# A change to a kernel

A Trainium2 kernel in raw Bass. Each change is traced through the code before it is run; then its result is given, and at the end why.

## The inputs

From the reference program:

~~~python
D_MODEL = 1024
BATCH = 1
SEQ = 2048
DEPTH = 1
DEC_BATCH = 8
DEC_SEQ = 8
PAST_LEN = 8192
PAGE_SIZE = 128
N_HEADS = 8
N_KV_HEADS = 2
HEAD_DIM = 64
GQA_GROUP = N_HEADS // N_KV_HEADS
N_IDX_HEADS = 8
D_IDX = 64
TOPK_MAX = 256
HGRN_HEADS = 4
HGRN_DK = 128
HGRN_DV = 128
HGRN_CHUNK = 64
NUM_BUCKETS = 32
MAX_EXACT = 16
MAX_DISTANCE = 128
ATTN_WIDTH = N_HEADS * HEAD_DIM
HGRN_WIDTH = HGRN_HEADS * HGRN_DV
MIX_WIDTH = ATTN_WIDTH + HGRN_WIDTH
D_FF = 4 * D_MODEL
QUERY_BLOCK = 128
EPS = 1e-6
kernel_name = "hymba_dsa_hgrn2_sandwich_step"
_drawn_inputs = setup_inputs
def setup_inputs(seed: int = 0) -> dict:
    key = jax.random.key(seed)
    ks = jax.random.split(key, 24)
    n_pages = PAST_LEN // PAGE_SIZE
    used = DEC_BATCH * n_pages
    n_phys = used + max(1, used // 4)
    proj = sum(_split_sizes())
    def nrm(k, shape, scale=1.0):
        return jax.random.normal(k, shape, dtype=jnp.float32) * scale
    def gain(k, shape):
        return 1.0 + nrm(k, shape, 0.02)
    page_table = jax.random.permutation(ks[0], n_phys)[:used].reshape(DEC_BATCH, n_pages).astype(jnp.int32)
    return {
        "x_prompt": nrm(ks[1], (BATCH, SEQ, D_MODEL)),
        "x_sample": nrm(ks[2], (DEC_BATCH, DEC_SEQ, D_MODEL)),
        "cache_k": nrm(ks[3], (DEPTH, n_phys, PAGE_SIZE, N_KV_HEADS, HEAD_DIM)),
        "cache_v": nrm(ks[4], (DEPTH, n_phys, PAGE_SIZE, N_KV_HEADS, HEAD_DIM)),
        "cache_idx_k": nrm(ks[5], (DEPTH, n_phys, PAGE_SIZE, D_IDX)),
        "state_hgrn": nrm(ks[6], (DEPTH, DEC_BATCH, HGRN_HEADS, HGRN_DK, HGRN_DV), 0.5),
        "page_table": page_table,
        "rel_bias": nrm(ks[7], (NUM_BUCKETS, N_HEADS), 0.5),
        "hgrn_lb_logits": nrm(ks[8], (DEPTH + 1, HGRN_HEADS * HGRN_DK)),
        "norm_pre_mix": gain(ks[9], (DEPTH, D_MODEL)),
        "norm_post_mix": gain(ks[10], (DEPTH, D_MODEL)),
        "norm_pre_mlp": gain(ks[11], (DEPTH, D_MODEL)),
        "norm_post_mlp": gain(ks[12], (DEPTH, D_MODEL)),
        "w_in": nrm(ks[13], (DEPTH, D_MODEL, proj), D_MODEL ** -0.5),
        "w_out": nrm(ks[14], (DEPTH, MIX_WIDTH, D_MODEL), MIX_WIDTH ** -0.5),
        "hgrn_out_norm": gain(ks[15], (DEPTH, HGRN_WIDTH)),
        "w_up": nrm(ks[16], (DEPTH, D_MODEL, D_FF), D_MODEL ** -0.5),
        "w_down": nrm(ks[17], (DEPTH, D_FF, D_MODEL), D_FF ** -0.5),
    }
def setup_inputs(seed=0):
    import zlib
    import numpy as np
    out = dict(_drawn_inputs(seed))
    spreads = {}
    factors = {'norm_post_mix': 10.737,
     'norm_pre_mlp': 37.81,
     'norm_post_mlp': 61.421,
     'hgrn_out_norm': 10.901,
     'rel_bias': 3.639,
     'cache_k': 3.232}
    for name, (base, spread) in spreads.items():
        noise = np.random.default_rng([zlib.crc32(name.encode()), seed]).standard_normal(out[name].shape)
        drawn = base * np.exp(spread * noise) if base else spread * noise
        out[name] = __import__('jax').numpy.asarray(drawn.astype(out[name].dtype))
    for name, factor in factors.items():
        out[name] = (out[name] * factor).astype(out[name].dtype)
    return out
~~~

## The kernel

This version passes the check below. Parts that the changes do not touch are left out, as marked.

~~~python
import math
from contextlib import ExitStack
import numpy as np
import concourse.bass as bass
from concourse import mybir
F32 = mybir.dt.float32
F32R = mybir.dt.float32r
BF16 = mybir.dt.bfloat16
I32 = mybir.dt.int32
ALU = mybir.AluOpType
ACT = mybir.ActivationFunctionType
AX = mybir.AxisListType
D = 1024
T = 2048
NS, TS = 8, 8
TA = T + NS * TS
P = 128
KD = D // P
HEADS, KVH, DH = 8, 2, 64
GROUP = HEADS // KVH
# ... lines 21 to 23 left out
PAST, PAGE = 8192, 128
# ... lines 25 to 28 left out
C_Q, C_K, C_V, C_QI, C_KI, C_WI, C_RQ, C_RF, C_RI, C_RG, PROJ = np.cumsum(
# ... lines 30 to 33 left out
SKEW = 3 * P
LEVELS = 7
LEAST_K = 1e-37
ST = 512
NST = T // ST
class Chain:
    def __init__(self, eng, sem, base=0):
        self.eng, self.sem, self.base, self.n = eng, sem, base, 0
# ... lines 42 to 45 left out
def memory(nc, ctx):
    def sb(name, shape, dt=F32):
        return ctx.enter_context(nc.sbuf_tensor(name, shape, dt))
    def ps(name, shape, dt=F32):
        return ctx.enter_context(nc.psum_tensor(name, shape, dt))
    def sem(name):
        return nc.alloc_semaphore(name)
    return sb, ps, sem
def own_semaphores(nc, stage, *args):
    with nc.cleanup_on_exit():
        stage(nc, *args)
def projections(nc, io, sc):
# ... lines 58 to 60 left out
    SR = NS * TS
# ... lines 62 to 67 left out
    with ExitStack() as ctx:
        sb, ps, sem = memory(nc, ctx)
# ... lines 70 to 73 left out
        ident = sb("identA", [P, P])
# ... lines 75 to 95 left out
        ident_in, gain_in, const_rdy = sem("a_ident"), sem("a_gain"), sem("a_const")
# ... lines 97 to 103 left out
        kv_rdy, g_mul, exf_done, q_rdy, rq_rdy, qi_rdy, v_rdy = (sem(f"a_{n}") for n in ("kv", "gmul", "exf", "q", "rq", "qi", "v"))
        freed_by = {"kv": kv_rdy, "rg": g_mul, "rf": exf_done, "q": q_rdy, "rq": rq_rdy, "qi": qi_rdy, "ri": v_rdy}
        expg_done, g_rdy, exr_done, r_rdy = sem("a_expg"), sem("a_grdy"), sem("a_exr"), sem("a_rrdy")
        f_rdy, ln_done, k_rdy, b_rdy = sem("a_f"), sem("a_ln"), sem("a_krdy"), sem("a_brdy")
# ... lines 108 to 135 left out
        with nc.Block() as block:
            @block.sync
            def _(sp):
                cols = io["w_in"][0].rearrange("(k p) c -> p k c", p=P)
                def load(g):
# ... lines 141 to 146 left out
                    elif kind == "q":
                        dst = raw[:, b, :].rearrange("p (k c n d) -> p k n c d", k=2, c=GROUP, n=KVH)
                        src = cols[:, own, C_Q:C_Q + ST].rearrange("p k (n c d) -> p k n c d", n=KVH, c=GROUP)
# ... lines 150 to 387 left out
            def _(dve):
# ... lines 389 to 462 left out
                def sample(p):
# ... lines 464 to 470 left out
                    if p == 15:
                        dve.wait_ge(exf_s, 1)
                        one_over(ex_f[:, :, :])
                        scale, shift = (lbt[:, n, :].rearrange("p (c o) -> p c o", o=1).to_broadcast([P, RH, SR]) for n in (3, 2))
# ... lines 475 to 658 left out
def recurrence_prompt(nc, io, sc, gidx, gkv, ahead):
    NCH = T // P
    ORDER = [6, 5, 0, 1, 2, 3, 4]
    SLOTS = LEVELS - 1
    SUBS = 2 * (LEVELS - 1)
    with ExitStack() as ctx:
        sb, ps, sem = memory(nc, ctx)
        qt, kt, bt = (sb(n, [P, 2, RH, P]) for n in ("r_q", "r_k", "r_b"))
        vt, gt = sb("r_v", [P, 2, RH, P]), sb("r_g", [P, 2, RH, P])
        ident = sb("identR", [P, P])
# ... lines 669 to 679 left out
        S = sb("state", [P, RH, P])
# ... lines 681 to 685 left out
        const_rdy = sem("r_const")
# ... lines 687 to 717 left out
        with nc.Block() as block:
            @block.sync
            def _(sp):
                sp.dma_start(ident[:, :], io["ident"]).then_inc(const_rdy, 16)
                sp.dma_start(lmask[:, :, :], io["levels_joined"]).then_inc(const_rdy, 16)
                def load(g, par):
                    for dst, src in ((bt, "rbT"), (qt, "rqT"), (kt, "rkT")):
                        sp.dma_start(dst[:, par, :, :],
                                     sc[src][:, :, bass.ds(g * P, P)].rearrange("h p t -> p h t")).then_inc(in_rdy[par], 16)
                    sp.dma_start(vt[:, par, :, :].rearrange("p h v -> p (h v)"),
                                 sc["ri"][bass.ds(g * P, P), :]).then_inc(in_rdy[par], 16)
                def load_gate(g, par):
                    sp.dma_start(gt[:, par, :, :].rearrange("p h v -> p (h v)"),
                                 sc["rg"][bass.ds(g * P, P), :]).then_inc(gate_rdy[par], 16)
# ... lines 732 to 742 left out
                sp.dma_start(kn[64:128, :, :], sc["kiT"][64:128, T:TA].rearrange("p (j t) -> p j t", j=NS)).then_inc(x_ld, 16)
# ... lines 744 to 767 left out
            def _(pool):
# ... lines 769 to 771 left out
                for n in range(4):
                    pool.indirect_dma_start(ahead["ki_rows"][:, n, :], None, io["cache_idx_k"][0].rearrange("a (c r) d -> (a c) (r d)", c=16),
                                            bass.IndirectOffsetOnAxis(ap=gidx[:, n, 0:1], axis=0)).then_inc(x_rows, 16)
# ... lines 775 to 791 left out
            def _(act):
# ... lines 793 to 801 left out
                def roots(g):
# ... lines 803 to 805 left out
                    act.activation(st[:, 3, :], st[:, 2, :], ACT.Exp, scale=-0.5).then_inc(rs_done, 1)
# ... lines 807 to 847 left out
            def _(dve):
# ... lines 849 to 861 left out
                dve.wait_ge(const_rdy, 32)
# ... lines 863 to 898 left out
                def body(g, j, par):
# ... lines 900 to 912 left out
                    for n in range(LEVELS):
                        dve.wait_ge(exp_done, LEVELS * g + n + 1)
                        _, x, _ = halves(X[:, ORDER[n], :], ORDER[n])
                        _, qs, _ = halves(flat(q), ORDER[n])
                        dve.tensor_tensor(x, x, qs, ALU.mult).then_inc(x_rdy, 1)
# ... lines 918 to 939 left out
            def _(pe):
                pe.wait_ge(const_rdy, 32)
# ... lines 942 to 986 left out
NT = T // P
FIRST = TOPK // P
SEARCHED = list(range(FIRST, NT))
NSRCH = len(SEARCHED)
WIDTH = [(i + 1) * P for i in range(NT)]
# ... lines 992 to 999 left out
        mine[who].append(i)
    return mine["dve"], mine["act"][0::2] + mine["act"][1::2]
# ... lines 1002 to 1007 stand in the diff
        bad_s = sb("badS", [P, NEWC], BF16)
        gidx = sb("gather_idx", [P, NS, 8], I32)
        gkv = sb("gather_kv", [P, NS, 4], I32)
        keep = {n: sb(n, [P, w], I32) for n, w in (("F", NSRCH), ("flip", NSRCH), ("F_s", 1), ("flip_s", 1))}
        with ExitStack() as place:
            at = memory(nc, place)[0]
            at("ahead_skip", [P, SOFF[NT] + NEWC + 2 * T + 4 * IH * P + NT * IH + 3 * P + 64])
            ahead = {n: at(n, shape, dt) for n, shape, dt in (
# ... lines 1016 to 1021 stand in the diff
            with ExitStack() as sctx:
                sb = memory(nc, sctx)[0]
                score_s = sb("scoreS", [P, NEWC])
                first = {n: sb(n, shape, dt) for n, shape, dt in (
                    ("kiT", [P, T], F32), ("ki_high", [P, T], F32R), ("qi_rows", [P, 2, IH, P], F32), ("qi_parts", [P, 2, IH, P], F32R),
                    ("wi", [P, NT, IH], F32), ("later", [P, P], I32), ("bits", [P, 32], I32), ("bits_negated", [P, 32], I32),
                    ("fold", [P, P], F32), ("fold_twice", [P, P], F32))}
                own_semaphores(nc, index_sample, io, sc, score_s, gidx, first, ahead)
# ... lines 1030 to 1037 stand in the diff
        src = sc["qiT"][:, 64 * half:64 * half + 64, i * P:(i + 1) * P].rearrange("b p t -> p b t")
        for r in range(0, P, 64):
            eng.dma_start(qr[r:r + 64, b, half:IH:2, :], src).then_inc(done, 16)
def score_prompt_and_search_sample(nc, io, sc, score, score_s, keep, first):
# ... lines 1042 to 1044 left out
    with ExitStack() as ctx:
        sb, ps, sem = memory(nc, ctx)
        kiT, kh, qr, qs, wi = (first[n] for n in ("kiT", "ki_high", "qi_rows", "qi_parts", "wi"))
# ... lines 1048 to 1052 left out
        pc, bt = ps("folded_counts", [P, ST])[:, 0:1], ps("bias_turned", [P, ST])[:, 0:SKEW]
        z_rdy = sem("i_zero")
        q_rdy = [sem(f"i_q{b}") for b in range(2)]
        dots_done, relu_done, acc_done = sem("i_dots"), sem("i_relu"), sem("i_acc")
        q_hi, q_lo = sem("i_q_hi"), sem("i_q_lo")
        rb, rb31 = sb("rel_bias", [BUCKETS, HEADS]), sb("rel_bias_far", [BUCKETS, HEADS])
        rbw = sb("rel_bias_wide", [BUCKETS, HEADS, P])
        boh = sb("bucket_of", [BUCKETS, SKEW])
        skew = sb("minus_bias", [P, HEADS, SKEW])
# ... lines 1062 to 1065 left out
        fold, fold2, biti, bitn = (first[n] for n in ("fold", "fold_twice", "bits", "bits_negated"))
# ... lines 1067 to 1079 left out
        with nc.Block() as block:
            @block.sync
            def _(sp):
                sp.dma_start(rb[:, :], io["rel_bias"]).then_inc(b_const, 16)
                sp.dma_start(rb31[:, :], io["rel_bias"][BUCKETS - 1:BUCKETS, :].to_broadcast([BUCKETS, HEADS])).then_inc(b_const, 16)
# ... lines 1085 to 1089 left out
                sp.wait_ge(bt_rdy, HEADS)
                sp.dma_start(sc["skew"].rearrange("h p w -> p h w"), skew[:, :, :]).then_inc(sk_out, 16)
                sp.wait_ge(sk_out, 16)
            @block.gpsimd
            def _(pool):
                for n in range(2, NSRCH):
                    b = n % 2
                    pool.wait_ge(q_rdy[b], 64 * (n // 2))
# ... lines 1098 to 1100 left out
                    pool.tensor_copy(qs[:, b, :, :], qr[:, b, :, :]).then_inc(q_hi, 1)
                    pool.wait_ge(q_hi, n - 1)
# ... lines 1103 to 1106 left out
            def _(pe):
                def fold_counts(r):
# ... lines 1109 to 1111 left out
                    pe.matmul(pc, fold[:, :], ca[:, :], start=False, stop=True).then_inc(folded, 1)
# ... lines 1113 to 1147 left out
            def _(dve):
# ... lines 1149 to 1170 left out
                for u, (i, c0, wide, h) in enumerate(UNITS):
                    if u == min(head_at) - 8:
# ... lines 1173 to 1175 left out
                        dve.tensor_copy(rbw[:, :, :], rb[:, :].rearrange("b (h o) -> b h o", o=1).to_broadcast([BUCKETS, HEADS, P]))\
# ... lines 1177 to 1179 left out
                    s, r = score[:, SOFF[i] + c0:SOFF[i] + c0 + wide], R[:, u % RB, 0:wide]
# ... lines 1181 to 1186 left out
                    if (h, c0 + wide) == (IH - 1, WIDTH[i]):
                        dve.wait_ge(acc_done, u + 1)
                        dve.copy_predicated(score[:, SOFF[i + 1] - P:SOFF[i + 1]], later[:, :], sent[:, :]).then_inc(z_rdy, 1)
                    if u in round_of:
                        count(round_of[u])
                    if u - 1 in head_at:
                        dve.wait_ge(bt_ps, head_at[u - 1] + 1)
                        dve.tensor_copy(skew[:, head_at[u - 1], :], bt).then_inc(bt_rdy, 1)
# ... lines 1195 to 1201 stand in the diff
    ACTS = slice(nd, nd + len(AT_))
    col = {i: n for n, i in enumerate(columns)}
    with ExitStack() as ctx:
        sb, ps, sem = memory(nc, ctx)
        F, flip = keep["F"], keep["flip"]
        Ff = F[:, :].bitcast(F32)
        jd = sb("junk_above", [P, T], BF16)
        sg, sq = sb("sides", [P, 2, T], BF16), sb("twice_unequal", [P, 2, T], BF16)
        ties, minus = sb("twice_ties_left", [P, T]), sb("minus_twos", [P, T], BF16)
        mark = sb("marks", [P, 2, T], BF16)
        bad = sb("bad_out", [P, 2, T], BF16)
# ... lines 1213 to 1218 left out
        const_rdy, chain, side_rdy, F_rdy, bad_rdy = (sem("b_" + n) for n in ("const", "chain", "side", "F", "bad"))
# ... lines 1220 to 1222 left out
        ident, lmask, ind = sb("identS", [P, P]), sb("level_masksS", [P, LEVELS + 1, P], I32), sb("seq_of", [NQ, NS])
# ... lines 1224 to 1228 left out
        lv, pK, pO, pR = ps("s_lv", [P, LV + 1, ST]), ps("s_pK", [NQ, ST]), ps("s_pO", [P, ST]), ps("s_pR", [NQ, ST])
        pS = lv[:, 0:2, :]
# ... lines 1231 to 1236 stand in the diff
        with nc.Block() as block:
            @block.sync
            def _(sp):
                sp.dma_start(later[:, :], io["later"]).then_inc(const_rdy, 16)
                for dst, n in ((q, "rqT"), (k, "rkT"), (bq, "rbT")):
                    sp.dma_start(dst[:, :, :], sc[n][:, :, T:TA].rearrange("h p t -> p h t")).then_inc(ld, 16)
                sp.dma_start(v[:, :], sc["ri"][T:TA, :]).then_inc(ld, 16)
                sp.dma_start(g[:, :], sc["rg"][T:TA, :]).then_inc(ld, 16)
                sp.dma_start(ident[:, :], io["ident"]).then_inc(ld, 16)
# ... lines 1246 to 1251 stand in the diff
                    if n == NSRCH - 2:
                        sp.wait_ge(d_st, 99)
                        sp.dma_start(sc["mix"][T:TA, 512:1024], mxs[:, :]).then_inc(sample_out, 16)
# ... lines 1255 to 1260 stand in the diff
            @block.gpsimd
            def _(pool):
# ... lines 1263 to 1268 left out
            def _(act):
                def recurrence():
# ... lines 1271 to 1273 left out
                    for j in range(NS):
                        act.activation(Vm[:, j, :], v[:, :], ACT.Copy, scale=ind[:, j:j + 1]).then_inc(v_rdy, 1)
                    act.wait_ge(d_st, 4)
                    link(act.activation(X[:, :, :], X[:, :, :], ACT.Abs))
                    link(act.activation(kd[:, :, :], kd[:, :, :], ACT.Exp, scale=-1.0))
                    link(act.activation(X[:, :, :], X[:, :, :], ACT.Exp, scale=-1.0))
# ... lines 1280 to 1300 left out
                def marks_out(n):
# ... lines 1302 to 1305 left out
                    act.activation(bad[:, n % 2, 0:w], mark[:, n % 2, 0:w], ACT.Relu, scale=BIG).then_inc(out_rdy, 1)
# ... lines 1307 to 1320 left out
            def _(dve):
# ... lines 1322 to 1398 left out
                dve.wait_ge(const_rdy, 16)
# ... lines 1400 to 1418 left out
            def _(pe):
                pe.wait_ge(ld, LOADED)
                pe.wait_ge(d_st, 12)
                for h in range(RH):
# ... lines 1423 to 1426 left out
                    mm = pe.transpose(pK[:, h * P:(h + 1) * P], kd[:, h, :], ident[:, :])
# ... lines 1428 to 1438 left out
                for h in range(RH):
                    mm = pe.transpose(pR[:, h * P:(h + 1) * P], oT[:, h * NQ:(h + 1) * NQ], ident[:, :])
                mm.then_inc(p_st, 1)
                pe.wait_ge(kdn_rdy, 1)
                pe.wait_ge(v_rdy, NS)
                for n in range(2 * RH):
                    h, j0 = n // 2, (n % 2) * 4
                    if n >= 2:
                        pe.wait_ge(ns_add, 4 * (n - 1))
# ... lines 1448 to 1454 stand in the diff
        sb, ps, sem = memory(nc, ctx)
        kT, kh = sb("kT", [P, KVH, T]), sb("k_high", [P, KVH, T], F32R)
# ... lines 1457 to 1468 stand in the diff
        wsum = sb("weight_sums", [P, 3, 2 * D])
        nmx, rs, rec = (sb(n, [P, 2, HEADS]) for n in ("minus_max", "row_sum", "one_over_sum"))
        om = sb("attn_rows", [P, 2, HEADS, DH])
        bad = sb("bad", [P, 2, T], BF16)
# ... lines 1473 to 1480 stand in the diff
        out_done = [sem(f"p_out{b}") for b in range(2)]
        lg_done, m_rdy, p_rdy = sem("p_lg"), sem("p_m"), sem("p_p")
# ... lines 1483 to 1489 stand in the diff
        steps = [(p, k) for p, (i, n) in enumerate(PAIRS) for k in range(i + 1)]
        first_step = np.cumsum([0] + [i + 1 for i, n in PAIRS]).tolist()
        chunks = [(u, c) for u, (i, h) in enumerate(UNITS) for c in range(0, WIDTH[i], ST)]
        first_chunk = [n for n, (u, c) in enumerate(chunks) if u % GROUP == 0 and c == 0] + [len(chunks)]
# ... lines 1494 to 1508 left out
                back_at.append(len(turn_at) + len(back_at))
        def freed(slot):
# ... lines 1511 to 1537 stand in the diff
                    if i >= 3:
                        sp.wait_ge(o_rdy, KVH * (i - 2))
                        sp.dma_start(sc["mix"][(i - 3) * P:(i - 2) * P, 0:512], om[:, (i - 3) % 2, :, :].rearrange("p h d -> p (h d)"))\
                            .then_inc(out_done[(i - 3) % 2], 16)
                for i in range(NT - 3, NT):
                    sp.wait_ge(o_rdy, KVH * (i + 1))
                    sp.dma_start(sc["mix"][i * P:(i + 1) * P, 0:512], om[:, i % 2, :, :].rearrange("p h d -> p (h d)"))\
                        .then_inc(out_done[i % 2], 16)
                for b in range(2):
                    sp.wait_ge(out_done[b], 16 * (NT // 2))
            @block.gpsimd
            def _(pool):
                def load_weights(c):
# ... lines 1551 to 1553 left out
                    if c < FPAIRS:
                        src, t = io["w_down"][0, 2 * c * P:2 * (c + 1) * P, :].rearrange("(o p) d -> p o d", p=P), t.rearrange("p (o d) -> p o d", o=2)
                    else:
                        f = c - FPAIRS
                        src = io["w_up"][0, :, 2 * f * P:2 * (f + 1) * P].rearrange("(k p) d -> p k d", p=P)
                        t = t.rearrange("p (k d) -> p k d", k=KD)
                    pool.dma_start(t, src).then_inc(w_in[c % 2], 16)
                def weight_sums(c):
# ... lines 1562 to 1585 left out
                    else:
                        pool.tensor_tensor(s2, s1, a11, ALU.subtract).then_inc(sums_rdy, 1)
                        pool.wait_ge(sums_rdy, 4 * c + 3)
                        pool.tensor_tensor(s4, a12, s2, ALU.subtract).then_inc(sums_rdy, 1)
# ... lines 1590 to 1600 stand in the diff
                        load_weights(1)
                    pool.wait_ge(q_lo, i + 1)
                    for c in range(sum(WITH_TILE[:i]), sum(WITH_TILE[:i + 1])):
                        weight_sums(c)
                for b in range(2):
# ... lines 1606 to 1612 stand in the diff
                def logits(n):
                    u, c = chunks[n]
                    i, h = UNITS[u]
# ... lines 1616 to 1619 left out
                    if n == first_far:
                        pe.wait_ge(k_lo, 2 * KVH)
                    w = min(ST, WIDTH[i] - c)
                    b0, b1 = max(c, (i - 1) * P, 0), min(c + w, (i + 1) * P)
                    pe.matmul(lg[:, n % 3, 0:w], qs[:, i % 2, h, :], kh[:, h // GROUP, c:c + w], start=True, stop=False,
                              skip_group_check=True)
                    mm = pe.matmul(lg[:, n % 3, 0:w], qs[:, i % 2, h, :], kT[:, h // GROUP, c:c + w].bitcast(F32R),
# ... lines 1627 to 1640 left out
                def turn(s):
                    p, k = steps[s]
                    if k == 0:
                        pe.wait_ge(p_rdy, GROUP * (p + 1))
# ... lines 1645 to 1659 left out
                def turn_back(p):
                    pe.wait_ge(ot_rdy, p + 1)
                    slot_free(back_at[p])
                    for g in range(GROUP):
                        mm = pe.matmul(pT[:, back_at[p] % 3, g * DH:(g + 1) * DH], OT[:, p % 2, g * P:(g + 1) * P], fold[:, :],
# ... lines 1665 to 1679 left out
                        step(s)
                for s in range(first_step[len(PAIRS) - 1], len(steps) + 4):
                    step(s)
# ... lines 1683 to 1692 stand in the diff
                    act.wait_ge(m_rdy, unit_end[u])
                    if i >= 2:
                        act.wait_ge(rec_rdy, p - 3)
                    e = E[:, p % 2, u % GROUP, 0:WIDTH[i]]
                    act.activation(e, e, ACT.Exp, bias=nmx[:, i % 2, h:h + 1], scale=-1.0,
# ... lines 1698 to 1707 left out
                    act.activation(OT[:, p % 2, :], pO[:, p % 2, :], ACT.Copy).then_inc(ot_rdy, 1)
                def step(s):
                    if s < len(steps):
# ... lines 1711 to 1729 stand in the diff
                            step(s)
                        if n > first_chunk[p] and n in unit_end:
                            u = unit_end.index(n)
                            exp(u)
                            if UNITS[u][1] == 2 and UNITS[u][0] + 1 < NT:
                                q_high(UNITS[u][0] + 1)
                    for s in left_over(p)[:2]:
                        step(s)
                    exp(GROUP * p + GROUP - 1)
                    for s in left_over(p)[2:]:
                        step(s)
                for s in range(first_step[len(PAIRS) - 1], len(steps) + 4):
# ... lines 1742 to 1753 stand in the diff
                def masked(n):
                    u, c = chunks[n]
                    i, h = UNITS[u]
                    p, x = u // GROUP, c // ST
# ... lines 1758 to 1767 left out
                    if n + 1 == unit_end[u] and i >= 2:
                        dve.wait_ge(p_rdy, u - 2 * HEADS + 1)
                    dve.tensor_tensor_reduce(E[:, p % 2, u % GROUP, c:c + w], lg[:, n % 3, 0:w], bad[:, i % 2, c:c + w],
# ... lines 1771 to 1775 left out
                def invert(p):
                    i, n = PAIRS[p]
                    hs = slice(GROUP * n, GROUP * (n + 1))
                    dve.wait_ge(p_rdy, GROUP * (p + 1))
                    dve.reciprocal(rec[:, i % 2, hs], rs[:, i % 2, hs]).then_inc(rec_rdy, 1)
                def finish(p):
                    i, n = PAIRS[p]
                    hs = slice(GROUP * n, GROUP * (n + 1))
# ... lines 1784 to 1787 left out
                    dve.tensor_tensor(om[:, i % 2, hs, :], pT[:, back_at[p] % 3, 0:GROUP * DH].rearrange("p (h d) -> p h d", h=GROUP),
                                      rec[:, i % 2, hs].rearrange("p (h o) -> p h o", o=1).to_broadcast([P, GROUP, DH]),
# ... lines 1790 to 1797 left out
                for p in range(len(PAIRS)):
                    for n in range(first_chunk[p], first_chunk[p + 1]):
# ... lines 1800 to 1809 stand in the diff
                        step(s)
                for s in range(first_step[len(PAIRS) - 1], len(steps) + 4):
                    step(s)
NQ = NS * TS
# ... lines 1814 to 1819 left out
HQ = HEADS * TS
def index_sample(nc, io, sc, score, gidx, first, ahead):
    NG, NB = 64, 3
    with ExitStack() as ctx:
        sb, ps, sem = memory(nc, ctx)
        ident, qb, wd, e2, W, kn, unseen, G = (ahead[n] for n in (
# ... lines 1826 to 1833 left out
        t_done, k_hi, k_lo, d_done, r_hi, r_lo, a_done, sc_rdy = (sem("x_" + n) for n in ("t", "kh", "kl", "d", "rh", "rl", "a", "s"))
        q_hi, q_lo, w_rdy, w_hi, w_lo = (sem("x_" + n) for n in ("qh", "ql", "w", "wh", "wl"))
        nd, nr_, na_ = sem("x_nd"), sem("x_nr"), sem("x_na")
        kiT, kh, qr, qs = (first[n] for n in ("kiT", "ki_high", "qi_rows", "qi_parts"))
        ki_in, q_in, const_in = sem("x_ki_in"), [sem(f"x_q_in{b}") for b in range(2)], sem("x_const_in")
        keys_hi, keys_lo, prompt_q_hi, prompt_q_lo = (sem("x_p_" + n) for n in ("k_hi", "k_lo", "q_hi", "q_lo"))
        HT = T // 2
        SPLIT_K, SPLIT_Q = (24, 28), (36, 40)
        with nc.Block() as block:
            @block.sync
            def _(sp):
                sp.dma_start(kiT[:, :], sc["kiT"][:, 0:T]).then_inc(ki_in, 16)
# ... lines 1846 to 1849 left out
                sp.dma_start(first["wi"][:, :, :], sc["wi"][0:T, :].rearrange("(i p) h -> p i h", p=P)).then_inc(const_in, 16)
                sp.wait_ge(const_in, 96)
            @block.gpsimd
            def _(pool):
                src = io["cache_idx_k"][0].rearrange("a (c r) d -> (a c) (r d)", c=16)
                for n in range(4, NG):
                    c, j = n // NS, n % NS
                    pool.wait_ge(t_done, n - 3)
                    pool.indirect_dma_start(G[:, n % 4, :], None, src,
                                            bass.IndirectOffsetOnAxis(ap=gidx[:, j, c:c + 1], axis=0)).then_inc(g_in[n % 4], 16)
# ... lines 1860 to 1909 left out
            def _(act):
                for n in range(NG + 2):
                    if n == 2:
                        act.activation(q2[:, 0, :, :], qb[:, :, :], ACT.Copy).then_inc(q_hi, 1)
                        act.wait_ge(w_rdy, NS)
                        act.activation(W2[:, 0, :, :], W[:, :, :], ACT.Copy).then_inc(w_hi, 1)
                    if n < NG:
# ... lines 1917 to 1919 left out
                        act.activation(KT[:, n % NB, 0, :], tp[:, n % NB, :], ACT.Copy).then_inc(k_hi, 1)
# ... lines 1921 to 1926 left out
                    if n in SPLIT_K:
# ... lines 1928 to 1930 left out
                        act.activation(kh[:, g * HT:(g + 1) * HT], kiT[:, g * HT:(g + 1) * HT], ACT.Copy).then_inc(keys_hi, 1)
                    if n in SPLIT_Q:
                        b = SPLIT_Q.index(n)
                        act.wait_ge(q_in[b], 64)
                        act.activation(qs[:, b, :, :], qr[:, b, :, :], ACT.Copy).then_inc(prompt_q_hi, 1)
# ... lines 1936 to 1939 left out
            def _(dve):
# ... lines 1941 to 1947 left out
                for n in range(NG + 5):
                    if n == 2:
                        dve.wait_ge(q_hi, 1)
# ... lines 1951 to 1953 left out
                    if n < NG:
                        dve.wait_ge(k_hi, n + 1)
# ... lines 1956 to 1962 left out
                    if n - 2 in SPLIT_K:
# ... lines 1964 to 1966 left out
                        dve.tensor_tensor(kiT[:, c].bitcast(F32R), kiT[:, c], kh[:, c].bitcast(F32), ALU.subtract).then_inc(keys_lo, 1)
# ... lines 1968 to 1980 left out
                dve.tensor_copy(score[:, NCOL:NEWC], tp[:, 1, 0:TS]).then_inc(sc_rdy, 1)
                dve.wait_ge(sc_rdy, 9)
                dve.copy_predicated(score[:, NCOL:NEWC], unseen[:, :], sent[:, :]).then_inc(sc_rdy, 1)
# ... lines 1984 to 1987 left out
def mark_sample(nc, io, score, bad, keep):
    NX, Y = NR // 2, 4
    NG = NX // Y
    with ExitStack() as ctx:
        sb, ps, sem = memory(nc, ctx)
# ... lines 1993 to 1995 left out
        before, own = sb("y_before", [P, NG, P]), sb("y_own", [P, 2, Y * P])
# ... lines 1997 to 1999 left out
        fold, back, backb = sb("y_fold", [P, P]), sb("y_back", [P, P]), sb("y_back_bf", [P, P], BF16)
# ... lines 2001 to 2010 left out
        with nc.Block() as block:
# ... lines 2012 to 2016 left out
            def _(pe):
                pe.wait_ge(ld, 32)
                for n in range(2):
                    pe.wait_ge(d_cnt, n + 1)
                    pe.matmul(pc[:, 0:1], fold[:, :], cd[:, :], start=True, stop=True).then_inc(folded, 1)
# ... lines 2022 to 2029 left out
            def _(act):
                act.wait_ge(F_rdy, 1)
                act.activation(side[:, :], score[:, :], ACT.Sign, bias=Ff[:, 0:1], scale=-1.0).then_inc(side_rdy, 1)
# ... lines 2033 to 2036 left out
            def _(dve):
# ... lines 2038 to 2040 left out
                dve.tensor_scalar(jd[:, :], score[:, :], cf[:, 0:1], None, ALU.is_ge, ALU.add, accum_out=cd[:, 0:1]).then_inc(d_cnt, 1)
# ... lines 2042 to 2048 left out
                dve.tensor_scalar(jd[:, :], score[:, :], Ff[:, 0:1], None, ALU.is_gt, ALU.add, accum_out=cd[:, 0:1]).then_inc(d_cnt, 1)
# ... lines 2050 to 2084 left out
def attend_sample_and_search_prompt(nc, io, sc, bad, gkv, score, keep):
    RC = 16
    NCK = NR // 4
    KB, VB, TB = 4, 4, 4
    NPAIR = NS // 2
    LASTP = NCK // 4
    with ExitStack() as ctx:
        sb, ps, sem = memory(nc, ctx)
        ident = sb("identZ", [P, P])
# ... lines 2094 to 2097 left out
        K, V = sb("k_rows", [P, KB, RC * P]), sb("v_rowsS", [P, VB, RC * P])
        turned = sb("turned", [P, TB, ST])
        L = sb("logitsS", [P, PAST + TS])
# ... lines 2101 to 2106 left out
        id_rdy, push_in, q_rdy, new_rdy, z = (sem("z_" + n) for n in ("id", "push", "q", "new", "z"))
# ... lines 2108 to 2143 left out
        with nc.Block() as block:
            @block.sync
            def _(sp):
                for dst, n in ((thr, "least_count"), (biti, "bits"), (bitn, "bits_negated")):
                    sp.dma_start(dst[:, :], io[n]).then_inc(search_rdy, 16)
                sp.dma_start(ident[:, :], io["ident"]).then_inc(id_rdy, 16)
                sp.wait_ge(z, 1)
                for h in range(HEADS):
                    n, g = h // GROUP, h % GROUP
                    sp.dma_start(qb[64 * n:64 * n + 64, :, h * TS:(h + 1) * TS],
                                 sc["qT"][g, 64 * n:64 * n + 64, T:TA].rearrange("p (j t) -> p j t", j=NS)).then_inc(q_rdy, 16)
# ... lines 2155 to 2159 left out
                        sp.dma_start(bn[r + h * TS:r + (h + 1) * TS, :], bass.AP(sc["skew"].tensor, h * P * SKEW + P - 1,
                                                                                 [[SKEW - 1, TS], [1, P + TS]])).then_inc(new_rdy, 16)
# ... lines 2162 to 2169 left out
            def _(pool):
                ksrc = io["cache_k"][0].rearrange("a (c r) n d -> (a c) (r n d)", c=8)
                vsrc = io["cache_v"][0].rearrange("a (c r) n d -> (a c) (r n d)", c=8)
                def place(g):
# ... lines 2174 to 2341 left out
            def _(dve):
# ... lines 2343 to 2401 left out
                for phase in range(NPAIR + 1):
# ... lines 2403 to 2412 left out
                    if phase < NPAIR:
                        dve.wait_ge(l_rdy, NCK * (phase + 1))
                        near = L[:, 0:PAST].rearrange("a (r p) -> a r p", p=P)[:, :, P - 2:P]
# ... lines 2416 to 2429 left out
SR = NS * TS
# ... lines 2431 to 2437 left out
DOWN_SUMS = {P5: 0, P6: 1, P7: 2, P4: 3}
# ... lines 2439 to 2446 left out
def output_and_mlp(nc, io, sc):
    TILES = NT + 1
# ... lines 2449 to 2462 left out
    ORDER = (P6, P7, P4, P1, P5, P2, P3)
# ... lines 2464 to 2466 left out
    BANKS, A_RAW, A_PARTS, B_RAW, S_RAW, S_PARTS = 6, 3, 2, 4, 3, 2
# ... lines 2468 to 2473 left out
    with ExitStack() as ctx:
        _, _, sem = memory(nc, ctx)
# ... lines 2476 to 2478 left out
        with ExitStack() as world:
# ... lines 2480 to 2489 left out
            gain, ident, st = sb("gain_pre_mlp", [P, KD]), sb("identO", [P, P]), sb("stats_out", [P, 4, 2 * TILES])
# ... lines 2491 to 2502 left out
        with ExitStack() as world:
# ... lines 2504 to 2518 left out
            fold = sb("foldD", [P, SR])
# ... lines 2520 to 2535 left out
        a_in, b_in = [sem(f"d_a{b}") for b in range(A_RAW)], [sem(f"d_b{b}") for b in range(B_RAW)]
        w_in, x1_in = [sem(f"d_w{b}") for b in range(S_RAW)], [sem(f"d_x1_{b}") for b in range(2)]
        const_in, xs_in, gpl_in = sem("d_const"), sem("d_xs"), sem("d_gpl")
        a_hi, a_lo, b_hi, b_lo = (sem("d_" + n) for n in ("a_hi", "a_lo", "b_hi", "b_lo"))
# ... lines 2540 to 2550 left out
        def place(n):
# ... lines 2552 to 2613 left out
        with nc.Block() as block:
            @block.sync
            def _(sp):
# ... lines 2617 to 2646 left out
                def load_b(m):
# ... lines 2648 to 2651 left out
                    if i in DOWN_PLAIN:
                        o, c = DOWN_PLAIN[i]
                        src = down[:, o, kp, c, :]
                    else:
                        src = sc["wt"][DOWN_SUMS[i], kp, :, :]
                    sp.dma_start(braw[:, m % B_RAW, :], src).then_inc(b_in[m % B_RAW], 16)
                def load_w(y):
                    if y >= S_RAW:
                        sp.wait_ge(w_lo, y - S_RAW + 1)
                    src = io["w_up"][0, y % 8 * P:(y % 8 + 1) * P, y // 8 * ST:(y // 8 + 1) * ST]
# ... lines 2662 to 3390 left out
    row = np.arange(P)
# ... lines 3392 to 3413 left out
    io = dict(io)
# ... lines 3415 to 3420 left out
    io = views(io)
# ... lines 3422 to 3424 left out
def kernel(**inputs):
# ... lines 3426 to 3431 left out
    io = {n: nc.dram_tensor("in_" + n, a.shape, mybir.dt.from_np(a.dtype), kind="ExternalInput").ap() for n, a in arrays.items()}
    for n, shape in _OUTS:
        io[n] = nc.dram_tensor("out_" + n, shape, F32, kind="ExternalOutput").ap()
    sc = {n: nc.dram_tensor("scratch_" + n, shape, F32).ap() for n, shape in _SCRATCH.items()}
    sc["bad"] = nc.dram_tensor("scratch_bad", (P, OFF[NT]), BF16).ap()
# ... lines 3437 to 3439 left out
~~~

## The check

Each version is built for the chip and then run in the instruction-level simulator with its race detector on. The run must end, and the outputs must be finite and agree with the reference within bounds. A version can fail by a data race, a semaphore race, a deadlock, NaN or inf, wrong values, a read of memory that it has not written, or a refusal by the build. The simulator fills memory that was never written with NaN and refuses most reads of bytes that still belong to an earlier tile. The race detector takes semaphore waits and drains, with what follows from them, as order. Queue order serves between TensorE's matmuls and transposes, except in the row-tile case below; on another engine it does not order a compute instruction's write after an earlier compute instruction's read, whatever the distance. It also counts as data races, when nothing orders them, two engines on one PSUM bank and 32-partition quadrant, reads included; two matmuls from different row tiles of one tiling mode into one bank and quadrant; and two Pool instructions in which different Q7 cores both read or both write the same 16 partitions, the cores being counted from each operand's start partition. A wait on an engine's compute instruction covers its earlier compute instructions. Most reads of SBUF or PSUM bytes last written under another tensor's name are refused, padding included.

## Change 1, to the kernel above

~~~diff
--- before.py
+++ after.py
@@ -1002,6 +1002,7 @@
 def search_columns(dt, at):
     nd0 = (len(dt) - 1) // 2
     return nd0, dt[:nd0] + at + dt[nd0:]
+PROBS_SKIP = 136000
 def attention(nc, io, sc):
     with ExitStack() as ctx:
         sb, _, _ = memory(nc, ctx)
@@ -1016,6 +1017,15 @@
                 ("identX", [P, P], F32), ("pages", [P, NS], I32), ("odd_half", [P, 2], F32), ("base", [P, 2, NS], I32),
                 ("qi_blocks", [P, NS, P], F32), ("wi_rows", [P, NS], F32), ("same_query", [P, 2, TS], F32),
                 ("wi_blocks", [P, NS, P], F32), ("ki_new", [P, NS, TS], F32), ("unseen", [P, TS], I32), ("ki_rows", [P, 4, ST], F32))}
+        with ExitStack() as place:
+            at = memory(nc, place)[0]
+            at("probs_skip", [P, PROBS_SKIP // 4])
+            probs = at("probs", [P, 2, GROUP, T])
+            entry = {"near": probs[:, 1, 1, :].rearrange("p (h w) -> p h w", h=HEADS),
+                     "q": probs[:, 1, 2, 0:HEADS * P].rearrange("p (h t) -> p h t", h=HEADS),
+                     "k": probs[:, 1, 2, HEADS * P:].rearrange("p (n t) -> p n t", n=KVH),
+                     "v": probs[:, 1, 3, :].rearrange("p (i n d) -> p i n d", i=NT, n=KVH),
+                     "ident": at("identP", [P, P])[:, :], "fold": at("foldP", [P, DH])[:, :]}
         own_semaphores(nc, recurrence_prompt, io, sc, gidx, gkv, ahead)
         with ExitStack() as pctx:
             score = memory(nc, pctx)[0]("score", [P, SOFF[NT]])
@@ -1030,8 +1040,8 @@
                 own_semaphores(nc, score_prompt_and_search_sample, io, sc, score, score_s, keep, first)
                 own_semaphores(nc, mark_sample, io, score_s, bad_s, keep)
             own_semaphores(nc, attend_sample_and_search_prompt, io, sc, bad_s, gkv, score, keep)
-            own_semaphores(nc, mark_prompt_and_recur_sample, io, sc, score, keep)
-        own_semaphores(nc, attend_prompt, io, sc)
+            own_semaphores(nc, mark_prompt_and_recur_sample, io, sc, score, keep, entry)
+        own_semaphores(nc, attend_prompt, io, sc, probs, entry)
 def load_index_queries(eng, sc, qr, n, done):
     i, b = SEARCHED[n], n % 2
     for half in range(2):
@@ -1195,7 +1205,7 @@
                 for r in LATE_UPDATE:
                     update(r)
                 dve.wait_ge(z_rdy, 1 + NSRCH)
-def mark_prompt_and_recur_sample(nc, io, sc, score, keep):
+def mark_prompt_and_recur_sample(nc, io, sc, score, keep, entry):
     LV = 3
     DT, AT_ = split_search()
     nd, columns = search_columns(DT, AT_)
@@ -1231,6 +1241,7 @@
         ld, states_in, a_st, d_st, p_st = sem("s_ld"), sem("s_states_in"), sem("s_act"), sem("s_dve"), sem("s_pe")
         sample_out, states_out = sem("s_out"), sem("s_states_out")
         pick, ns_mm, ns_add = sem("s_pick"), sem("s_nsmm"), sem("s_nsadd")
+        entry_in = sem("b_entry")
         filled, v_rdy, kdn_rdy, oT_rdy = sem("s_filled"), sem("s_v_by_seq"), sem("s_kdn"), sem("s_oTr")
         LOADED = 16 * 8
         TILES = SEARCHED[1:] + SEARCHED[:1]
@@ -1246,6 +1257,15 @@
                 sp.dma_start(lmask[:, :, :], io["levels"]).then_inc(ld, 16)
                 sp.dma_start(ind[:, :], io["seq_of"]).then_inc(ld, 16)
                 sp.dma_start(S0[:, :, :], io["state_hgrn"][0].rearrange("j h d v -> d (j h) v")).then_inc(states_in, 16)
+                for r in range(0, P, 64):
+                    sp.dma_start(entry["k"][r:r + 64, :, :], sc["kT"][:, 0:ST].rearrange("(n p) t -> p n t", n=KVH)).then_inc(entry_in, 16)
+                    for n in range(KVH):
+                        sp.dma_start(entry["q"][r:r + 64, GROUP * n:GROUP * (n + 1), :],
+                                     sc["qT"][:, 64 * n:64 * n + 64, 0:P].rearrange("b p t -> p b t")).then_inc(entry_in, 16)
+                sp.dma_start(entry["near"], bass.AP(sc["skew"].tensor, P - 1, [[SKEW - 1, P], [P * SKEW, HEADS], [1, 2 * P]])).then_inc(entry_in, 16)
+                sp.dma_start(entry["v"].rearrange("p i n d -> p i (n d)"), io["v_prompt"].rearrange("(i p) d -> p i d", p=P)).then_inc(entry_in, 16)
+                sp.dma_start(entry["ident"], io["ident"]).then_inc(entry_in, 16)
+                sp.dma_start(entry["fold"], io["fold"][:, 0:DH]).then_inc(entry_in, 16)
                 sp.wait_ge(early_rdy, 1)
                 sp.dma_start(sc["bad"][:, 0:OFF[FIRST]], early[:, :]).then_inc(const_rdy, 16)
                 for n, i in enumerate(TILES):
@@ -1255,6 +1275,7 @@
                     sp.wait_ge(out_rdy, n + 1)
                     sp.dma_start(sc["bad"][:, OFF[i]:OFF[i + 1]], bad[:, n % 2, 0:WIDTH[i]]).then_inc(out_done[n % 2], 16)
                 sp.wait_ge(sample_out, 16)
+                sp.wait_ge(entry_in, 16 * 10)
                 sp.wait_ge(const_rdy, 32)
                 for b in range(2):
                     sp.wait_ge(out_done[b], 16 * (NSRCH // 2))
@@ -1448,7 +1469,7 @@
                     pe.matmul(pS[:, n % 2, :].rearrange("p (j v) -> p j v", j=4), kdn[:, h, :], Vm[:, j0:j0 + 4, h * P:(h + 1) * P],
                               start=True, stop=True).then_inc(ns_mm, 1)
 FPAIRS = FF // P // 2
-def attend_prompt(nc, io, sc):
+def attend_prompt(nc, io, sc, E, entry):
     PAIRS = [(i, n) for i in range(NT) for n in range(KVH)]
     UNITS = [(i, GROUP * n + g) for i, n in PAIRS for g in range(GROUP)]
     with ExitStack() as ctx:
@@ -1457,12 +1478,8 @@
         VS = sb("v_parts", [P, NT, KVH, 2, DH], F32R)
         qr, qs = sb("q_rows", [P, 2, HEADS, P]), sb("q_parts", [P, 2, HEADS, P], F32R)
         identr = sb("ident_rounded", [P, P], F32R)
-        fold = sb("foldP", [P, DH])
         bias = sb("bias_parts", [P, 2, HEADS, 2 * P], F32R)
-        E = sb("probs", [P, 2, GROUP, T])
-        V = E[:, 1, 0, :].rearrange("p (i n d) -> p i n d", i=NT, n=KVH)
-        near = E[:, 1, 1, :].rearrange("p (h w) -> p h w", h=HEADS)
-        ident = E[:, 1, 3, ST:ST + P]
+        near, V, k_first, ident, fold = (entry[n] for n in ("near", "v", "k", "ident", "fold"))
         ET = sb("probs_T", [P, 3, 2, ST], F32R)
         OT = sb("attn_T", [P, 2, ST])
         least = sb("least_so_far", [P, 2, 4])
@@ -1473,8 +1490,7 @@
         lg = ps("minus_logits", [P, 3, ST])
         pT = ps("p_T", [P, 3, ST])
         pO = ps("attn", [P, 2, ST])
-        const_rdy, v_rdy = sem("p_const"), sem("p_v")
-        k_rdy = [sem(f"p_k{x}") for x in range(2)]
+        k_rdy = sem("p_k")
         K_PIECES = (slice(0, ST), slice(ST, T))
         q_rdy = [sem(f"p_q{b}") for b in range(2)]
         bad_in = [sem(f"p_bad{b}") for b in range(2)]
@@ -1483,7 +1499,7 @@
         t_done, th_rdy, tl_rdy, pv_done = sem("p_t"), sem("p_th"), sem("p_tl"), sem("p_pv")
         ot_rdy, r_done, rec_rdy, o_rdy = sem("p_ot"), sem("p_r"), sem("p_rec"), sem("p_o")
         k_hi, k_lo, q_hi, q_lo, v_hi, v_lo = (sem("p_" + n) for n in ("k_hi", "k_lo", "q_hi", "q_lo", "v_hi", "v_lo"))
-        b_in, b_hi, b_lo = (sem("p_" + n) for n in ("b", "b_hi", "b_lo"))
+        b_hi, b_lo = sem("p_b_hi"), sem("p_b_lo")
         w_in, sums_out = ([sem(f"p_{n}{b}") for b in range(2)] for n in ("w", "sums_out"))
         sums_rdy = sem("p_sums")
         WITH_TILE = [0, 0, 0, 0, 1, 1, 2, 2, 2, 3, 3, 3, 4, 4, 4, 3]
@@ -1511,27 +1527,22 @@
             if slot in turn_at:
                 return "turned", turn_at.index(slot) + 1
             return "folded", back_at.index(slot) + 1
+        def q_raw(i):
+            return qr[:, i % 2, :, :] if i else entry["q"]
         with nc.Block() as block:
             @block.sync
             def _(sp):
-                def keys(x):
-                    for n in range(KVH):
-                        for r in range(0, P, 64):
-                            sp.dma_start(kT[r:r + 64, n, K_PIECES[x]], sc["kT"][64 * n:64 * n + 64, K_PIECES[x]]).then_inc(k_rdy[x], 16)
-                keys(0)
-                sp.dma_start(ident, io["ident"]).then_inc(const_rdy, 16)
-                sp.dma_start(fold[:, :], io["fold"][:, 0:DH]).then_inc(const_rdy, 16)
                 for i in range(NT):
                     b = i % 2
                     if i == 1:
-                        sp.dma_start(V[:, :, :, :].rearrange("p i n d -> p i (n d)"),
-                                     io["v_prompt"].rearrange("(i p) d -> p i d", p=P)).then_inc(v_rdy, 16)
-                        keys(1)
+                        for n in range(KVH):
+                            for r in range(0, P, 64):
+                                sp.dma_start(kT[r:r + 64, n, K_PIECES[1]], sc["kT"][64 * n:64 * n + 64, K_PIECES[1]]).then_inc(k_rdy, 16)
                     if i >= 2:
                         sp.wait_ge(q_lo, i - 1)
                         sp.wait_ge(m_rdy, unit_end[HEADS * (i - 1) - 1])
                     sp.dma_start(bad[:, b, 0:WIDTH[i]], sc["bad"][:, OFF[i]:OFF[i + 1]]).then_inc(bad_in[b], 16)
-                    for n in range(KVH):
+                    for n in range(KVH if i else 0):
                         src = sc["qT"][:, 64 * n:64 * n + 64, i * P:(i + 1) * P].rearrange("b p t -> p b t")
                         for r in range(0, P, 64):
                             sp.dma_start(qr[r:r + 64, b, GROUP * n:GROUP * (n + 1), :], src).then_inc(q_rdy[b], 16)
@@ -1590,11 +1601,10 @@
                         dst = sc["ws"][c - FPAIRS, :, :, :].rearrange("s p d -> p s d")
                     pool.wait_ge(sums_rdy, 4 * c + 4)
                     pool.dma_start(dst, wsum[:, (2 * c + 1) % 3, :].rearrange("p (s d) -> p s d", s=4)).then_inc(sums_out[c % 2], 16)
-                pool.dma_start(near, bass.AP(sc["skew"].tensor, P - 1, [[SKEW - 1, P], [P * SKEW, HEADS], [1, 2 * P]])).then_inc(b_in, 16)
                 for i in range(NT):
                     b = i % 2
                     pool.wait_ge(q_hi, i + 1)
-                    pool.tensor_tensor(qs[64:P, b, :, :], qr[64:P, b, :, :], qs[64:P, b, :, :].bitcast(F32),
+                    pool.tensor_tensor(qs[64:P, b, :, :], q_raw(i)[64:P, :, :], qs[64:P, b, :, :].bitcast(F32),
                                        ALU.subtract).then_inc(q_lo, 1)
                     if i == 1:
                         load_weights(0)
@@ -1606,7 +1616,6 @@
                     pool.wait_ge(sums_out[b], 16 * FPAIRS)
             @block.tensor
             def _(pe):
-                pe.wait_ge(const_rdy, 32)
                 pe.wait_ge(k_lo, KVH)
                 pe.wait_ge(b_lo, 1)
                 first_far = next(n for n, (u, c) in enumerate(chunks) if c)
@@ -1683,10 +1692,11 @@
             @block.scalar
             def _(act):
                 def q_high(i):
-                    act.wait_ge(q_rdy[i % 2], 64 * (i // 2 + 1))
+                    if i:
+                        act.wait_ge(q_rdy[i % 2], 64 * ((i + 1) // 2))
                     if i >= 2:
                         act.wait_ge(lg_done, unit_end[HEADS * (i - 1) - 1])
-                    act.activation(qs[:, i % 2, :, :], qr[:, i % 2, :, :], ACT.Copy).then_inc(q_hi, 1)
+                    act.activation(qs[:, i % 2, :, :], q_raw(i), ACT.Copy).then_inc(q_hi, 1)
                 def exp(u):
                     i, h = UNITS[u]
                     p = u // GROUP
@@ -1711,19 +1721,16 @@
                         p_high(s)
                     if s - 1 in first_step[1:]:
                         o_copy(first_step.index(s - 1) - 1)
-                def keys_high(x):
-                    act.wait_ge(k_rdy[x], 64)
+                def keys_high(x, src):
                     for n in range(KVH):
-                        act.activation(kh[:, n, K_PIECES[x]], kT[:, n, K_PIECES[x]], ACT.Copy, scale=-1.0).then_inc(k_hi, 1)
-                keys_high(0)
-                act.wait_ge(const_rdy, 32)
+                        act.activation(kh[:, n, K_PIECES[x]], src[:, n, :], ACT.Copy, scale=-1.0).then_inc(k_hi, 1)
+                q_high(0)
+                keys_high(0, k_first)
                 act.activation(identr[:, :], ident, ACT.Copy).then_inc(b_hi, 1)
-                q_high(0)
-                act.wait_ge(b_in, 16)
                 act.activation(bias[:, 0, :, :], near, ACT.Copy).then_inc(b_hi, 1)
-                act.wait_ge(v_rdy, 16)
-                act.activation(VS[:, :, :, 0, :], V[:, :, :, :], ACT.Copy).then_inc(v_hi, 1)
-                keys_high(1)
+                act.activation(VS[:, :, :, 0, :], V, ACT.Copy).then_inc(v_hi, 1)
+                act.wait_ge(k_rdy, 64)
+                keys_high(1, kT[:, :, K_PIECES[1]])
                 for p in range(len(PAIRS)):
                     for n in range(first_chunk[p], first_chunk[p + 1]):
                         for s in beside(p, n):
@@ -1742,12 +1749,12 @@
                     step(s)
             @block.vector
             def _(dve):
-                def keys_low(x):
+                def keys_low(x, src):
                     for n in range(KVH):
                         dve.wait_ge(k_hi, KVH * x + n + 1)
-                        dve.scalar_tensor_tensor(kT[:, n, K_PIECES[x]].bitcast(F32R), kT[:, n, K_PIECES[x]], -1.0,
+                        dve.scalar_tensor_tensor(kT[:, n, K_PIECES[x]].bitcast(F32R), src[:, n, :], -1.0,
                                                  kh[:, n, K_PIECES[x]].bitcast(F32), ALU.mult, ALU.subtract).then_inc(k_lo, 1)
-                keys_low(0)
+                keys_low(0, k_first)
                 dve.wait_ge(b_hi, 2)
                 dve.tensor_tensor(bias[:, 1, :, :], near, bias[:, 0, :, :].bitcast(F32), ALU.subtract).then_inc(b_lo, 1)
                 dve.wait_ge(b_lo, 1)
@@ -1800,10 +1807,10 @@
                         masked(n)
                         if n == GROUP - 1:
                             dve.wait_ge(v_hi, 1)
-                            dve.tensor_tensor(VS[:, :, :, 1, :], V[:, :, :, :], VS[:, :, :, 0, :].bitcast(F32),
+                            dve.tensor_tensor(VS[:, :, :, 1, :], V, VS[:, :, :, 0, :].bitcast(F32),
                                               ALU.subtract).then_inc(v_lo, 1)
                             dve.wait_ge(v_lo, 1)
-                            keys_low(1)
+                            keys_low(1, kT[:, :, K_PIECES[1]])
                         for s in beside(p, n):
                             step(s)
                     for s in left_over(p):
~~~

### Trace

1. Hunks in diff order.
- `PROBS_SKIP = 136000` is new.
- `attention`: a `place` scope allocates a skip, `probs` [P,2,4,2048] F32, `identP` and `foldP`, and builds `entry` views "near", "q", "k", "v", "ident", "fold".
- The last two stages take `entry`/`probs`.
- `mark_prompt_and_recur_sample`: new semaphore `entry_in`, DMAs on SP into the entry views, and a wait for 160.
- `attend_prompt`: own `foldP`, `probs` and ident view dropped; V moves from slot (1,0) to (1,3).
- `const_rdy`, `v_rdy`, `b_in` and `k_rdy[0]` are removed; `k_rdy` is single.
- SP's first loads are removed, as are tile 0's q loads and the Pool `near` DMA; `q_raw(0)` is the entry view.
- PE loses its `const_rdy` wait.
- ACT and DVE get `keys_high(x, src)` and `keys_low(x, src)`; `q_rdy` counts change; V is used as an AP.

2. Does `attend_prompt`, allocated from the same base, run into `probs` at base+136000? Bytes per partition: kT 16384, kh 16384, VS 16384 (49152); qr and qs 8192 each (65536); identr 512 (66048); bias 16384 (82432); ET 12288 (94720); OT 4096 (98816); least 32 (98848); wsum 24576 (123424); nmx, rs, rec 192 (123616); om 4096 (127712); bad 8192 (135904). The next line is the PSUM tensor `lg`, so the printed list is whole, and 135904 < 136000. All sizes are multiples of 32, so rounding adds nothing. `attend_prompt` is called outside `pctx` but inside the outer `ctx`, which is the scope in which `place` opened, so the base is the same.

3. Does the top fit? `probs` takes 65536, `identP` 512, `foldP` 256: base+202304. The old `attend_prompt` needed base + 135904 + 65536 + 256 = base+201696, so growth is 608 bytes. The base is bad_s + gidx 256 + gkv 128 + four small tensors. 64 queries over 8192 keys on 128 partitions make 4096 columns plus TS=8, so bad_s is about 8208 bytes and the base about 8.8 KB. The top is about 211,100 against 224 KiB less 16 KiB of scratch (212,992), the size the Trainium skill gives in its SBUF page. It fits by under 2 KiB; the NCOL line is left out, so the base is an inference.

4. Do tensors of `mark_prompt_and_recur_sample` lie on the entry bytes? The lowest entry view is "near", at 136000 + 5·8192 = base+176960. That stage holds score: 128·(3+…+16) = 17024 floats, 68096 bytes. Then jd 4096, sg 8192, sq 8192, ties 8192, minus 4096, mark 8192, bad 8192: 117248. Below "near" 59712 bytes remain. Known others include lmask 4096, S0 [P,32,128] 16384, Vm [.,8,512] 16384, q/k/bq 3072, v and g 4096, ident and later 1024; about 45 KB, plus X, kd, kdn, oT, mxs and early of a few KB each. Most of lines 1213–1228 are left out, so the total cannot be formed. The parts named reach the mid fifties of KB; no printed line shows an overlap. V's move out of slot (1,0), at base+168768, agrees with a limit between those two addresses. This stays open as a risk, not a finding.

5. Entry DMAs: are shapes and counts right? "k" is `probs[:, 1, 2, 1024:]` as [P,2,512]; the destination [64,2,512] matches `sc["kT"][:, 0:ST]` split as n=2, p=64. "q" is [P,8,128]; each DMA writes [64,4,128] from `sc["qT"]` with b=4. "near" is [P,8,256] from [[383,128],[49152,8],[1,256]]. "v" is 16·128 = 2048 floats, the whole of slot (1,3). Both r halves cover partitions 0–127. All are F32, no cast, so SP may issue them. Count: 2·(1+2) + 4 = 10, and `sp.wait_ge(entry_in, 16 * 10)` needs every one, so a partial count cannot satisfy it. The sources (kT, qT, skew, v_prompt) come from earlier stages; skew's writer waited on `sk_out`. Closed.

6. Who orders ACT's first read, `q_high(0)`, now without a wait? SP waits for `entry_in` inside the earlier stage's Block, and the stages already pass tensors such as `score`, `keep` and `gkv` in that form. The bytes were written under the names `probs`, `identP` and `foldP`, the names read here. `probs` is the same handle E uses, so no other name intervenes while step 4 holds.

7. Does E overwrite entry data too early? Pair 0 writes E[:,0]. Pair 1 (u=4..7, width 128) writes E[:,1,0..3,0:128] at chunks n=4..7.
- n=4: slot 0 holds no entry view.
- n=5: "near". ACT's read raises `b_hi` to 2 and DVE waits for 2; DVE's own read is covered by `dve.wait_ge(b_lo, 1)`.
- n=6: "q". ACT's read gives `q_hi`, Pool waits for it, and Pool's read gives `q_lo`. PE needs the low half in qs before logits of tile 0, and DVE needs the logits. The PE wait is in lines left out, but Pool still makes `q_lo` and the chain's consumers are untouched.
- n=7: "v". DVE reads V at `n == GROUP - 1`, n=3, after `v_hi`, then `dve.wait_ge(v_lo, 1)`. Both reads finish before n=7.
- "k" (columns 1024 up) is overwritten only at widths above 1024; its reads feed `k_lo`, and PE waits `k_lo >= KVH` before any logits. Closed.

8. Removed PE wait on `const_rdy`. PE uses `fold`, written a stage earlier, and identr, made before `b_hi` 2, which precedes `b_lo` 1, still waited for by PE. Closed.

9. Query counts. Slot 0 is loaded at i=2,4,…,14, slot 1 at 1,3,…,15, 64 each. ACT waits 64·((i+1)//2): i=1: 64; i=2: 64; i=3: 128; i=4: 128; i=14: 448 (seven loads); i=15: 512 (eight). All exact. SP reloads a slot after `q_lo` i-1, which covers tile i-2's readers. For i=2 slot 0 of qr is fresh and nobody read it.

10. Keys. kT[...,0:512] is no longer loaded; DVE writes it from `k_first` and kh as F32R, [128,512] each, and PE reads it after `k_lo`. Piece 1 is loaded at SP's i==1 by four DMAs, 64, and `act.wait_ge(k_rdy, 64)` is exact. DVE's in-place `keys_low(1, ...)` waits for k_hi 3 and 4, ACT's reads.

11. Deadlock? SP issues piece 1 at i=1 with no wait in front. ACT's startup needs only that. DVE needs k_hi 1, 2 and b_hi 2; Pool needs q_hi 1; SP's i=2 needs q_lo 1 and the m_rdy of tile 1. q_high(1) follows exp of unit h==2, and its loads are at i=1. No cycle.

12. Operands: Pool reads `q_raw(0)[64:P, :, :]` and qs, both at partition 64 in SBUF. DVE inputs all start at partition 0. V, near and fold are APs used with plain slices. Legal.

13. Weighing. The riskiest new access is masked's write at n=7 over "v", closed by `dve.wait_ge(v_lo, 1)`; the tightest layout, 135904 against 136000, also closes. What is left is the unprinted size of the marking stage below base+176960. The forecast is a pass.

Verdict before the run: it passes the check (chance of passing: 82 in 100).

### Result

The version passed the check. It also gave the right result on a Trainium2 chip.

## Why change 1 passed

A near version failed with a data race:

~~~text
RaceCondition: Single-core race (core 0)
WRITE(probs) without proper synchronization with prior op WRITE(bad) that updates p_bad1 to 128, but this WRITE only waited on p_bad1 >= 112 since its last clear or decrement (1473 increments before that are not counted). The prior op is SDMA packets on HWDGE queue of SP (qSPDynamicHW) engines 0,1,2,3,4,5,6,7,8,9,10,11,12,13,14,15 (#799 on engine 0).
[cut]
~~~

From that version to this one:

~~~diff
--- before.py
+++ after.py
@@ -1003,5 +1003,5 @@
     nd0 = (len(dt) - 1) // 2
     return nd0, dt[:nd0] + at + dt[nd0:]
-PROBS_SKIP = 135488
+PROBS_SKIP = 136000
 def attention(nc, io, sc):
     with ExitStack() as ctx:
~~~

The easiest break was space. `probs` is now allocated above a fixed skip, while `attend_prompt` allocates its own tensors again from the same base, so the two are disjoint only if `PROBS_SKIP` is at least as large as those tensors together.

The printed tensors, `kT` through `bad`, add up to 135904 bytes per partition. `PROBS_SKIP = 136000` leaves 96 bytes.

The near version's 135488 puts the start of `probs` 416 bytes inside `bad`. Slot 1 of `bad` spans 131808 to 135904, so its columns 1840 to 2047 lie under the first 104 floats of `probs`, E[:, 0, 0]. Among tiles using slot 1, tile 13 is 1792 wide and stays clear; only tile 15, 2048 wide, reaches them.

Its load is the eighth on `p_bad1`, raising it to 16·8 = 128. The message says the earlier WRITE(bad) updates `p_bad1` to 128, while the WRITE(probs) had waited only for 112, seven loads. The writer of `probs` is not named; likely it is `masked`, storing an earlier tile's logits on DVE.

The rule comes from the message: two writes of the same bytes need an order between them. With 136000 no byte is shared.

The trace in hindsight. The forecast was right. Step 2 decided it: 135904 bytes recount correctly and fall below 136000, which is exactly the margin that the near version lacked. One detail is false: step 11 says that SP's i=2 needs `m_rdy` of tile 1, but `unit_end[HEADS * (i - 1) - 1]` at i=2 is `unit_end[7]`, the last unit of tile 0; its finding of no cycle stands.

Step 3's top, about 211,100 of 212,992, rested on a base whose `NCOL` line is left out; the build confirms that it fits. Step 4 could not total the marking stage below base+176960 and named tensors partly by guess; the pass settles that no harmful overlap showed there, not the total itself. Step 7 leaned on PE waits in left-out lines, and those held too.

Step 13 called `masked`'s write over "v" the riskiest access and put the layout second; the near version's run shows the layout as the place that broke.

To carry over. When a buffer is placed above a hand-written skip so that it outlives one stage into another, add up in bytes every tensor that the later stage allocates under it; a shortfall may touch only the widest tile of one slot.
